# A change to a kernel

A Trainium2 kernel in raw Bass. Each change is traced through the code before it is run; then its result is given, and at the end why.

## The inputs

From the reference program:

~~~python
D_MODEL = 1024
BATCH = 1
SEQ = 512
DEPTH = 1
DEC_BATCH = 8
DEC_SEQ = 8
PAST_LEN = 4096
PAGE_SIZE = 128
HEAD_DIM = 64
N_HEADS_A = 8
WIDTH_A = N_HEADS_A * HEAD_DIM
MOBA_BLOCK = 256
MOBA_TOPK = 3
Q_CHUNK = 128
N_HEADS_B = 8
WIDTH_B = N_HEADS_B * HEAD_DIM
D_DECAY_LORA = 64
D_AAA_LORA = 64
D_GATE_LORA = 128
RWKV_PROJ = 3 * WIDTH_B + D_DECAY_LORA + D_AAA_LORA + D_GATE_LORA
PROJ_W = 3 * WIDTH_A + RWKV_PROJ + 2 * D_MODEL
D_FF = 2816
CONV_W = 3
RMS_EPS = 1e-6
GN_EPS = 64e-5
SPLIT_IN = (WIDTH_A, 2 * WIDTH_A, 3 * WIDTH_A, 3 * WIDTH_A + RWKV_PROJ)
SPLIT_B = (WIDTH_B, 2 * WIDTH_B, 3 * WIDTH_B, 3 * WIDTH_B + D_DECAY_LORA, 3 * WIDTH_B + D_DECAY_LORA + D_AAA_LORA)
kernel_name = 'hybrid_moba_rwkv7_convffn_step'
~~~

The reference program's inputs, by name, type and shape:

~~~text
x_prompt: float32 [1, 512, 1024]
x_sample: float32 [8, 8, 1024]
cache_k: float32 [1, 320, 128, 8, 64]
cache_v: float32 [1, 320, 128, 8, 64]
page_table: int32 [8, 32]
state_wkv: float32 [1, 8, 8, 64, 64]
state_tshift: float32 [1, 8, 1792]
state_conv: float32 [1, 8, 2, 5632]
ln1_g: float32 [1, 1024]
w_in: float32 [1, 1024, 5376]
w_br_a: float32 [1, 512, 1024]
mu: float32 [1, 1792]
w0: float32 [1, 512]
w2: float32 [1, 64, 512]
a0: float32 [1, 512]
a2: float32 [1, 64, 512]
g2: float32 [1, 128, 512]
k_k: float32 [1, 512]
k_a: float32 [1, 512]
r_k: float32 [1, 8, 64]
lnx_g: float32 [1, 512]
lnx_b: float32 [1, 512]
w_br_b: float32 [1, 512, 1024]
w_o: float32 [1, 1024, 1024]
ln2_g: float32 [1, 1024]
w_up: float32 [1, 1024, 5632]
conv_w: float32 [1, 3, 5632]
conv_b: float32 [1, 5632]
w_down: float32 [1, 2816, 1024]
lnf_g: float32 [1024]
~~~

## The kernel

This version passes the check below. Parts that the changes do not touch are left out, as marked.

~~~python
from contextlib import ExitStack
import numpy as np
import concourse.bass as bass
from concourse import mybir
F32 = mybir.dt.float32
F32R = mybir.dt.float32r
I32 = mybir.dt.int32
ALU = mybir.AluOpType
ACT = mybir.ActivationFunctionType
AX = mybir.AxisListType
P = 128
D = 1024
KT = D // P
SEQ = 512
DB, DT = 8, 8
NS = DB * DT
T = SEQ + NS
HALF = T // 2
HD = 64
HP = 4
WA = 512
NPB = 1792 // P
NG = D // P
# ... lines 24 to 30 left out
PAIRS = DB // 2
PER = NBLK + 1
STEPS = PAIRS * PER
# ... lines 34 to 37 left out
SAMPLE_POS = 7
CHUNK_STAGES = 17
# ... lines 40 to 44 left out
C = 64
NCH = SEQ // C
# ... lines 47 to 56 left out
W_GATE = 26
W_OUT = W_GATE + 3 * NG
# ... lines 59 to 68 left out
CV = {}
# ... lines 70 to 120 left out
class Line:
    def __init__(self, eng, sem, base=0):
        self.eng, self.sem, self.base, self.n = eng, sem, base, 0
    def did(self, ins):
        ins.then_inc(self.sem, 1)
        self.n += 1
        return ins
    def settle(self):
        self.eng.wait_ge(self.sem, self.base + self.n)
# ... lines 130 to 160 left out
def layout():
# ... lines 162 to 164 left out
    for i in range(STEPS):
        for part in range(4):
            now += ((5, 2)[i % PER == 0], 0, (12, 4)[i % PER == 0] + (12, 3)[(i + 1) % PER == 0], 0)[part]
            for _ in range(1 + part % 2):
                k = a // 3 % 4 + 1
                if part % 2 and a < 3 * UNITS and (i, part) not in unit_at and unit_free <= now + 5 and 48 * a <= 3 * UNITS * (i + 1):
                    if (i, part) in chunk_at:
# ... lines 172 to 175 left out
                    unit_at[i, part] = a
# ... lines 177 to 179 left out
                elif n < STAGES and (i, part) not in chunk_at and chunk_free <= now + (5 if last_unit is None else 8) and now + weight_of(n)[0] / 2 <= 40 + 16.5 * (4 * i + part + 1):
                    if n >= SAMPLE_POS * CHUNK_STAGES + 8 and (last_unit is None or i < last_unit + 4):
# ... lines 182 to 185 left out
                    chunk_at[i, part] = n
                    n += 1
    assert n == STAGES and a == 3 * UNITS, (n, a)
    return chunk_at, unit_at
CHUNK_AT, UNIT_AT = layout()
LAST_UNIT = max(i for i, part in UNIT_AT)
SAMPLE_END = max(i for (i, part), n in CHUNK_AT.items() if n < SAMPLE_POS * CHUNK_STAGES + SAMPLE_STAGES)
# ... lines 193 to 210 stand in the diff
          yT, kT_out, v_out, vs_out, wkvp, tsh_out, conv_out, wkvs):
    ctx = ExitStack()
    with ctx:
        with nc.sbuf_tensor("below_ptab", [P, ARENA], F32), nc.sbuf_tensor("ptab", [1, DB * NPG], I32) as ptab:
            pass
        placed = [0]
        def view(at, *shape, dtype=F32):
            placed[0] += 1
            n = int(np.prod(shape))
            assert at + n <= ARENA and at % ALIGN == 0, (at, n)
            with ExitStack() as scope:
                if at:
                    scope.enter_context(nc.sbuf_tensor(f"before{placed[0]}", [P, at], F32))
                v = scope.enter_context(nc.sbuf_tensor(f"buffer{placed[0]}_at{at}", [P, n], dtype))[:, :]
            if len(shape) == 2:
                return v.rearrange("p (a b) -> p a b", a=shape[0])
            if len(shape) == 3:
                return v.rearrange("p (a b c) -> p a b c", a=shape[0], b=shape[1])
            return v
        def split_view(at, *shape):
            return view(at, *shape, dtype=F32R)
        xh, xl = split_view(37760, KT, T), split_view(4608, KT, T)
        xh1 = split_view(17920, KT, T)
# ... lines 234 to 239 stand in the diff
        wlg = [split_view(27392 + 1024 * i, KT, P) for i in range(4)]
        oah, oal = split_view(4608, HP, T), split_view(13312, HP, T)
        ybh, ybl = split_view(6912, HP, T), split_view(15616, HP, T)
        mh, ml = split_view(22528, KT, T), split_view(17920, KT, T)
        wuh = [split_view(13312 + 1024 * i, KT, P) for i in range(2)]
        hhl = split_view(18176, NF, T)
        WD_AT = (15360, 9216, 10624, 12032)
        wdh = [split_view(a, KH, P) for a in (16768, 37760, 39168, 40576)]
        wdl = [split_view(a, KH, P) for a in WD_AT]
        ps = ctx.enter_context(nc.psum_tensor("ps", [P, 8, 512], F32))
# ... lines 250 to 259 left out
        yb = view(15616, HP, T)
        ub = [view(13312 + 600 * i, 600) for i in range(2)]
        df = view(13312 + 1200, 600)
# ... lines 263 to 269 stand in the diff
        vp = view(2304, 4, WA)
        vsm = view(42368, WA)
        rw = view(25088, 20, T)
        R, K, V, AL, BE = (rw[:, 4 * i:4 * i + 4, :] for i in range(5))
        wad = view(36608, T)
        gd = view(36608 + T, T)
        aa = view(37760, 2, HP, C)
        mm1 = view(38272, 2, HP, C)
        mkv = view(38784, 2, HP, C)
        bk = view(39296, 2, HP, C)
        tt = view(39808, 2, HP, C)
        amt = view(40320, LEVELS - 1, HP, C)
        xx = view(41600, HP, C)
        ww = view(41856, HP, C)
        uu = view(42112, HP, C)
# ... lines 285 to 299 left out
        w2a2, g2 = lo[:, 0:WA], lo[:, WA:2 * WA]
# ... lines 301 to 335 left out
        ident, ones, bones, causal = (cst[:, CV[n]:CV[n] + P] for n in ("ident", "ones", "bones", "causal"))
        geps = cst[:, CV["geps"]:CV["geps"] + 1]
        spread = cst[:, CV["spread"]:CV["spread"] + P]
# ... lines 339 to 353 left out
        def mone(name, at=0):
            a = CV[name] + at
            return cst[:, a:a + 64].rearrange("p (o b) -> p o b", o=1).to_broadcast([P, HP, C])
        def pcol(name, i):
            if isinstance(i, int):
                return pv[:, PV[name] + i:PV[name] + i + 1]
            return pv[:, bass.ds(i + PV[name], 1)]
# ... lines 361 to 366 left out
        def pair(b):
            return ps[:, 2 * b:2 * b + 2, 0:HALF]
        def lin(a):
            return a.rearrange("p (h n) -> p h n", h=2)
        def lin3(a):
            return a.rearrange("p o (h n) -> p (o h) n", h=2)
        def q4(bank, j=0):
            return ps[:, bank, 256 * j:256 * j + 256].rearrange("p (a b) -> p a b", a=HP)
        def q8(bank):
            return ps[:, bank, :].rearrange("p (c a b) -> p c a b", c=2, a=HP)
        def two_banks():
# ... lines 378 to 383 stand in the diff
            for hp in range(HP):
                for half in range(2):
                    yield hp, slice(64 * half, 64 * half + 64)
# ... lines 387 to 389 left out
        w_a, w_g, w_u, w_d = sems("w_in", 4), sems("w_gate", 3), sems("w_up", 4), sems("w_down", 4)
        w_hi, w_lo, xh_ready, xs_even, xs_odd, hh_hi, hh_lo, yb_split, oa_split, st_stored = (sem(n) for n in (
# ... lines 392 to 403 left out
        ch_g, ch_ev, ch_amt, ch_x, ch_xe, ch_d, ch_te, ch_w, ch_we, ch_u, ch_ue, ch_y, ch_ye, ch_s, st_ready = (sem(n) for n in (
            "c_gram", "c_gram_out", "c_levels", "c_x", "c_x_out", "c_d", "c_t", "c_w", "c_w_out", "c_u", "c_u_out",
            "c_y", "c_y_out", "c_s", "state_ready"))
        ss_ex, ss_w, ss_we, ss_u, ss_ue, ss_y, ss_s, ss_st = (sem(n) for n in (
            "ss_exp", "ss_w", "ss_w_out", "ss_u", "ss_u_out", "ss_y", "ss_s", "ss_state"))
        sa_q, sa_lg, sa_lo, sa_gs, sa_ex, sa_tp, sa_tc, sa_pv, sa_oe, sa_m, sa_w, sa_ob, sa_ot, sa_oo = (sem(n) for n in (
            "s_q", "s_logits", "s_lowest", "s_gate_sum", "s_exp", "s_transposed", "s_pt", "s_pv", "s_o_out", "s_least", "s_weights",
            "s_o", "s_ot", "s_oa"))
        gn_mm, gn_dev, gn_sq, gn_rt, gn_nm, gn_aff, gn_out, yb_hi = (sem(n) for n in (
            "gn_mm", "gn_deviation", "gn_sq", "gn_rt", "gn_normed", "gn_affine", "gn_out", "yb_hi"))
        ga_mm, m_done, ga_sig, gn_rc = sem("gate_mm"), sem("m_done"), sem("gate_sigmoid"), sem("gn_inverse")
        ga_free = sems("gate_free", 4)
        o_mm, h_done = sem("o_mm"), sem("h_done")
# ... lines 417 to 424 left out
        def _(e):
            def w_tile(n):
# ... lines 427 to 430 left out
                e.dma_start(wr[n % 4], w_in[IN_ORDER[n]]).then_inc(w_a[n % 4], 16)
# ... lines 432 to 466 left out
            for f in range(FILLS):
# ... lines 468 to 472 left out
                elif f == STATES_OUT:
                    e.wait_ge(ss_st, HP)
# ... lines 475 to 478 left out
                elif f == GATES_IN:
                    e.wait_ge(st_ready, NCH + 1)
                    e.dma_start(wkvp, st[:, :, :].rearrange("p a b -> p (a b)")).then_inc(st_stored, 16)
                    for s in range(2):
                        e.dma_start(wrg[s], w_in[26 + 8 * s]).then_inc(w_g[s], 16)
                    e.dma_start(wrg[2], w_br[0]).then_inc(w_g[2], 16)
                fill(f)
# ... lines 486 to 505 stand in the diff
                        e.wait_ge(o_mm, (1, 6, 6, 1)[s])
                    else:
                        e.wait_ge(up_mm, it * 4 + (s - 3))
                    e.dma_start(wr[s], tile_of(w_up, it * 2 + (s // 2 + NF * (s % 2)))).then_inc(w_u[s], 16)
            up_tiles(0)
            e.wait_ge(o_mm, KT)
# ... lines 512 to 527 left out
            e.wait_ge(st_stored, 16)
            e.wait_ge(stored, 16 * N_STORES)
        @block.tensor
        def _(e):
# ... lines 532 to 537 left out
            def halves_of(b):
                return [(ps[:, 2 * b + h, 0:HALF], slice(h * HALF, (h + 1) * HALF)) for h in range(2)]
            def padded_of(b):
                return [(ps[:, 2 * b, 0:256], slice(0, 256)), (ps[:, 2 * b + 1, 0:320], slice(256, T))]
            def project(outs, w, act, nk, done, k0=0, start=True, stop=True, a0=0, act_ready=None):
                for k in range(nk):
                    if act_ready is not None:
                        act_ready(a0 + k)
                    i = split_product(outs, (w[0][:, k0 + k, :], w[1][:, k0 + k, :]), (row_of(act[0], a0 + k), row_of(act[1], a0 + k)),
                                      start and k == 0, stop and k == nk - 1)
                i.then_inc(done, 1)
# ... lines 549 to 675 left out
            def gram(n, k):
# ... lines 677 to 680 left out
                if k == 0 and n:
                    e.wait_ge(ch_ye, n - (n > SAMPLE_POS))
                if k == 2:
                    e.wait_ge(st_ready, n + 1 - (n > SAMPLE_POS))
                if k == 0 and n == SAMPLE_POS + 1:
                    e.wait_ge(ss_st, HP)
# ... lines 687 to 711 left out
            def chunk_w(c):
                e.wait_ge(st_ready, c + 1)
                sA = AL[:, :, cols_of(c)]
                for a in range(2):
                    cols = slice(a * C, (a + 1) * C)
# ... lines 717 to 729 left out
            def chunk_y(c):
# ... lines 731 to 739 left out
                for a in range(2):
                    cols = slice(a * C, (a + 1) * C)
# ... lines 742 to 757 left out
            def sample_w(hp):
                if hp == 0:
                    e.wait_ge(s_s0, 16)
                cols = slice(hp * C, (hp + 1) * C)
# ... lines 762 to 774 left out
            def sample_y(hp):
                e.wait_ge(ss_ue, 1)
                cols = slice(hp * C, (hp + 1) * C)
# ... lines 778 to 786 left out
            def sample_s(hp):
                exu, exv = (ex[2], ex[3]) if hp % 2 == 0 else (ex[0], ex[1])
                e.wait_ge(ss_ex, 2 * HP + hp + 1)
                if hp >= 2:
                    e.wait_ge(ss_st, hp - 1)
# ... lines 792 to 859 left out
            def out_turn(p):
                e.wait_ge(sa_ob, p + 1)
                e.wait_ge(sa_oe, min(STEPS, PER * (p + 1) + 12))
                e.transpose(ps[:, 6, 0:P], acc[0], ident).then_inc(sa_ot, 1)
            def chunk_stage(n):
# ... lines 865 to 869 left out
                elif k < 4:
                    gram(number(c), k)
                elif k < 14:
# ... lines 873 to 917 stand in the diff
                if k0 == 0:
                    e.wait_ge(w_lo, W_GATE + gate_tile(c, s) + 1)
# ... lines 920 to 926 stand in the diff
                    i = split_product(halves_of(s), (wh[s][:, k, :], wlg[s][:, k, :]), (xh[:, k, :], xlg[:, k, :]), k == 0, k == KT - 1)
                if k1 == KT:
                    i.then_inc(ga_mm, 1)
            qk_step(0)
            for i in range(STEPS):
                if i:
                    turn_step(i)
                chunk_stage(CHUNK_AT.get((i, 0)))
                end_work(i, 0)
                attention(UNIT_AT.get((i, 1)))
                chunk_stage(CHUNK_AT.get((i, 1)))
# ... lines 938 to 940 left out
                if i + 1 < STEPS:
                    qk_step(i + 1)
                chunk_stage(CHUNK_AT.get((i, 2)))
# ... lines 944 to 947 left out
                chunk_stage(CHUNK_AT.get((i, 3)))
            def branches(c):
                e.wait_ge(w_lo, W_GATE + gate_tile(c, 2) + 1)
                for s, act in ((3, (ybh, ybl)), (2, (oah, oal))):
                    if c:
                        e.wait_ge(ga_free[s], c)
                    else:
# ... lines 955 to 961 stand in the diff
                    if c == 0:
                        out_turn(PAIRS - 1)
                    gate_part(c + 1, 1, 0, KT)
                branches(c)
            for i in range(KT):
                e.wait_ge(w_lo, W_OUT + i + 1)
                if i == 0:
                    e.wait_ge(ga_free[0], NG)
                elif i < 3:
# ... lines 971 to 977 stand in the diff
                e.wait_ge(w_lo, W_UP + q + 1)
                if q < 3:
                    e.wait_ge(h_done, (7, 8, 6)[q])
# ... lines 981 to 984 left out
                project(padded_of(s), (wuh[s % 2], wl[s]), xs, KT, up_mm, act_ready=xn_split(2) if q == 0 else None)
                if q == 0:
                    e.wait_ge(ga_free[3], NG)
                    square_sums(1)
            for i, (c, h) in enumerate(HALVES):
# ... lines 990 to 995 left out
                project(halves_of(c % 3), (wdh[i % 4], wdl[i % 4]), (hhh, hhl), KH, dn_mm, start=(h == 0), stop=(h == 1),
# ... lines 997 to 1000 left out
        def _(e):
            def square_part(n, k):
                if k >= 3:
                    e.wait_ge(sq_sum, 6 * n + k - 2)
                e.activation(sqs[n][k % 2] if k else sqa[n], (x if n else x0)[:, k, :], ACT.Square).then_inc(sq_ready, 1)
            def root(n):
                e.wait_ge(ms_ready, n + 1)
                e.activation(rs, rs, ACT.Sqrt).then_inc(rt_ready, 1)
            def w_split(hi, raw, arrived, n):
                e.wait_ge(arrived, n)
                e.activation(hi[:, :, :], raw, ACT.Copy).then_inc(w_hi, 1)
# ... lines 1012 to 1017 left out
            for k in range(KT):
                e.wait_ge(s_x[k // 2], 16)
                e.activation(xh1[:, k, :], x0[:, k, :], ACT.Copy, scale=pcol("ln1", k)).then_inc(xh_ready, 1)
# ... lines 1021 to 1029 left out
            def lora_out(hp):
                for w, (dst, name) in enumerate(((AL, "w0"), (BE, "a0"))):
                    e.wait_ge(pr_w, 2 * hp + w + 1)
                    e.activation(lin(dst[:, hp, :]), pair(2 + w), ACT.Sigmoid, bias=pcol(name, hp)).then_inc(pr_sig, 1)
            def decays(hp):
# ... lines 1035 to 1038 left out
                e.activation(f, BE[:, hp, :], ACT.Identity, bias=omka[:, hp:hp + 1], scale=pcol("ka", hp)).then_inc(pr_exp, 1)
# ... lines 1040 to 1043 left out
                e.activation(total, total, ACT.Exp, scale=EM05).then_inc(pr_exp, 1)
            for m_ in range(NR + NQ):
# ... lines 1046 to 1051 left out
                elif 2 <= m_ < 6:
                    e.wait_ge(xm_done, m_)
                    e.activation(tmp[m_ - 2], K[:, m_ - 2, :], ACT.Square, scale=pcol("kk", m_ - 2)).then_inc(pr_sq, 1)
# ... lines 1055 to 1058 left out
                elif m_ == 7:
                    e.wait_ge(pr_mx, 1)
                    e.activation(knr, knr, ACT.Sqrt).then_inc(pr_rt, 1)
# ... lines 1062 to 1095 left out
            def weights(p):
                e.wait_ge(sa_m, p + 1)
                e.activation(wt, bm, ACT.Exp, bias=sc[:, 0:1], scale=-1.0).then_inc(sa_w, 1)
            def pt_out(i):
# ... lines 1100 to 1102 left out
                if i % PER == 0:
                    for s in range(2):
                        mine = slice(16 * s, 16 * s + 16)
# ... lines 1106 to 1111 left out
            def chunk_copies(n):
# ... lines 1113 to 1117 left out
                    e.activation(xx[:, :, :], q4(0), ACT.Copy).then_inc(ch_xe, 1)
                elif c is not None and k == 14:
                    e.wait_ge(ch_w, c + 1)
                    e.activation(by_bank(ww), two_banks(), ACT.Copy).then_inc(ch_we, 1)
# ... lines 1122 to 1142 stand in the diff
                    for k in range(2 * (i - LAST_CHUNK) - 2, 2 * (i - LAST_CHUNK)):
                        e.activation(xh[:, k, :], x[:, k, :], ACT.Copy, scale=pcol("ln1", k)).then_inc(xh_ready, 1)
# ... lines 1145 to 1159 stand in the diff
            exp_step(0)
            for i in range(STEPS):
                pt_out(i)
                attention(UNIT_AT.get((i - 1, 3)))
                chunk_copies(CHUNK_AT.get((i, 0)))
                end_work(i, 0)
                chunk_copies(CHUNK_AT.get((i, 1)))
                attention(UNIT_AT.get((i, 1)))
                o_out(i)
                if i + 1 < STEPS:
                    exp_step(i + 1)
                chunk_copies(CHUNK_AT.get((i, 2)))
                end_work(i, 2)
                chunk_copies(CHUNK_AT.get((i, 3)))
                if i > PER and i % PER == 2:
                    weights(i // PER - 1)
            weights(PAIRS - 1)
            def gate_sigmoid(c, s):
                e.wait_ge(ga_free[s], c + 1)
                e.activation(gt[c % 2][s], gt[c % 2][s], ACT.Sigmoid).then_inc(ga_sig, 1)
            for c in range(NG):
                for s in range(2):
# ... lines 1182 to 1199 stand in the diff
            h_out(KT - 3)
            h_out(KT - 2)
            w_split(wuh[1], wr[1], w_u[1], 16)
            h_out(KT - 1)
# ... lines 1204 to 1207 left out
            for q in range(2 * NF):
# ... lines 1209 to 1214 left out
                e.activation(cc[s], cu[s][:, 2:594], ACT.Identity, bias=pcol("cb", col), scale=pcol("cw2", col)).then_inc(up_c0, 1)
                n = q + 2
                if n < 2 * NF:
                    w_split(wuh[n % 2], wr[n % 4], w_u[n % 4], 16 * (n // 4 + 1))
                else:
                    w_split(wdh[n - 2 * NF], wd[n - 2 * NF], w_d[n - 2 * NF], 16)
# ... lines 1221 to 1236 left out
        def _(e):
            def w_split(n, lo, raw, hi):
                e.wait_ge(w_hi, n + 1)
                e.tensor_tensor(lo[:, :, :], raw, hi[:, :, :], ALU.subtract).then_inc(w_lo, 1)
# ... lines 1241 to 1245 left out
            def square_sum(n, k):
# ... lines 1247 to 1249 left out
                e.tensor_tensor(sqa[n], sqa[n], sqs[n][k % 2], ALU.add).then_inc(sq_sum, 1)
# ... lines 1251 to 1253 left out
            def decayed(hp):
# ... lines 1255 to 1259 left out
                e.tensor_tensor(R[:, hp, :], R[:, hp, :], up_to, ALU.mult).then_inc(pr_r, 1)
# ... lines 1261 to 1278 left out
                    e.wait_ge(ch_x, products(chunk_of(n)))
                for l in range(LEVELS - 1):
                    i = e.tensor_tensor(amt[:, l, :, :], aa[:, 1, :, :], mone("lvl", 128 + 64 * l), ALU.mult)
                i.then_inc(ch_amt, 1)
# ... lines 1283 to 1292 stand in the diff
            square_sum(1, KT - 3)
            square_sum(1, KT - 2)
            w_split(W_UP + 1, wl[1], wr[1], wuh[1])
            e.wait_ge(o_mm, KT)
# ... lines 1297 to 1300 left out
            for q in range(2 * NF):
# ... lines 1302 to 1311 left out
                if n < 2 * NF:
                    w_split(W_UP + n, wl[n % 4], wr[n % 4], wuh[n % 2])
# ... lines 1314 to 1321 left out
        def _(e):
# ... lines 1323 to 1350 left out
            for k in range(1, KT - 1):
# ... lines 1352 to 1354 left out
                e.tensor_tensor(sqa[0], sqa[0], sqs[0][k % 2], ALU.add).then_inc(sq_sum, 1)
# ... lines 1356 to 1361 left out
            for j in range(2):
                cols = slice(256 * j, 256 * j + 256)
                for t4 in range(5):
                    bank = ((0, 1, 2, 3, 4), (6, 7, 0, 1, 2))[j][t4]
                    e.wait_ge(v_tile, 5 * j + t4 + 1)
                    if t4 < 4:
                        e.tensor_scalar(vp[:, t4, cols], ps[:, bank, 0:256], rsc[:, t4:t4 + 1], None, ALU.mult).then_inc(v_evac, 1)
                    else:
# ... lines 1370 to 1372 left out
                        e.tensor_copy(vsm[0:NS, cols], d).then_inc(v_evac, 1)
            SH = 2
            e.wait_ge(s_c1, 64)
            def shift(m_, dst):
# ... lines 1377 to 1387 left out
                e.scalar_tensor_tensor(out=dst[:, SEQ:T].rearrange("p (b n) -> p b n", b=DB),
                                       in0=df[:, 513:585].rearrange("p (b n) -> p b n", b=DB)[:, :, 0:8], scalar=mu,
                                       in1=u[:, 514:586].rearrange("p (b n) -> p b n", b=DB)[:, :, 0:8],
                                       op0=ALU.mult, op1=ALU.add).then_inc(xm_done, 1)
# ... lines 1392 to 1435 left out
            for m_ in range(NR + NQ):
# ... lines 1437 to 1440 left out
                else:
# ... lines 1442 to 1448 left out
                    else:
                        e.tensor_tensor(lin(kf[:, c - HP, :]), pair(m_ % 2), lin(rs), ALU.mult).then_inc(qk_out, 1)
                if m_ == 6:
                    e.wait_ge(pr_ss, 1)
                    e.tensor_scalar(lin(knr), pair(2), 1e-24, None, ALU.max).then_inc(pr_mx, 1)
                elif m_ == 8:
                    e.wait_ge(pr_rt, 1)
                    e.reciprocal(knr, knr).then_inc(pr_rc, 1)
# ... lines 1457 to 1480 left out
            e.sem_inc(st_ready, 1)
            e.sem_inc(pr_done, 1)
            def gram_out(n, k):
                masks = ("ms0", "ms1") if n == SAMPLE_POS else ("mp0", "mp1")
                e.wait_ge(ch_g, n * 4 + (k + 1))
                if k == 0:
# ... lines 1487 to 1493 left out
                    e.tensor_tensor(tt[:, :, :, :], tt[:, :, :, :], mpair("eye2"), ALU.add).then_inc(ch_te, 1)
# ... lines 1495 to 1501 left out
            def d_out(c, l):
                e.wait_ge(ch_d, products(c) + (l + 1))
                e.tensor_tensor(tt[:, :, :, :], tt[:, :, :, :], q8(2), ALU.add).then_inc(ch_te, 1)
# ... lines 1505 to 1509 left out
            def new_state(hp):
# ... lines 1511 to 1514 left out
                e.tensor_tensor(s0[:, hp, :, :], s0[:, hp, :, :],
                                lc[:, hp, 8:16].rearrange("p (b o) -> p b o", o=1).to_broadcast([P, DB, C]), ALU.mult).then_inc(ss_st, 1)
# ... lines 1517 to 1563 left out
            def low_step(i):
                p, j = i // PER, i % PER
                e.wait_ge(sa_lg, i + 1)
                if j == 0:
                    d = ps[:, 7, 0:NS]
                    e.tensor_tensor(d, d, cst[:, CV["newm"] + p * NS:CV["newm"] + (p + 1) * NS], ALU.add).then_inc(sa_gs, 1)
# ... lines 1570 to 1573 left out
            def gate_step(i):
                p, j = i // PER, i % PER
                if j:
                    e.wait_ge(sa_ex, i + 1)
                    e.tensor_reduce(gsum[p % 2][:, j - 1:j], ps[:, 7, 0:BLK], AX.X, ALU.add).then_inc(sa_gs, 1)
# ... lines 1579 to 1609 left out
            def combine(p, blocks):
# ... lines 1611 to 1621 left out
                if blocks[-1] == PER - 1:
                    e.wait_ge(own["acc"], (p + 1) * PER)
                    e.tensor_tensor(acc[0], acc[0], acc[1], ALU.add).then_inc(sa_ob, 1)
            def o_rows(p):
                e.wait_ge(sa_ot, p + 1)
# ... lines 1627 to 1633 left out
            def chunk_out(n):
# ... lines 1635 to 1644 left out
                elif k == 16:
                    e.wait_ge(ch_y, c + 1)
                    e.tensor_copy(by_bank(R[:, :, cols_of(c)]), two_banks()).then_inc(ch_ye, 1)
# ... lines 1648 to 1650 left out
                    e.tensor_tensor(st[:, :, :], st[:, :, :], lc[:, :, c:c + 1].to_broadcast([P, HP, C]), ALU.mult).then_inc(st_ready, 1)
# ... lines 1652 to 1659 left out
            def att_norm(u):
# ... lines 1661 to 1663 left out
                la.did(e.reciprocal(rin[:, j:j + 2], rsm[:, j:j + 2]))
                la.settle()
# ... lines 1666 to 1676 left out
                    att_max(a // 3)
                elif a % 3 == 2:
                    att_out(a // 3)
            def att_second(a):
# ... lines 1681 to 1717 stand in the diff
                    e.wait_ge(oa_hi, 1)
                    e.tensor_tensor(oal[:, :, 0:SEQ], oa[:, :, 0:SEQ], oah[:, :, 0:SEQ], ALU.subtract).then_inc(oa_split, 1)
                if (i, part) == (STEPS - 1, 0):
                    for hp in range(HP):
                        e.wait_ge(yb_hi, hp + 1)
                        e.tensor_tensor(ybl[:, hp, :], yb[:, hp, :], ybh[:, hp, :], ALU.subtract).then_inc(yb_split, 1)
                if (i, part) == (STEPS - 1, 2):
                    e.wait_ge(sa_pv, STEPS - 1)
                    gate_out(0, 0)
            def gate_out(c, s):
                e.wait_ge(ga_mm, gate_products(c, s))
                e.tensor_tensor(lin(gt[c % 2][s]), pair(s), lin(rs), ALU.mult).then_inc(ga_free[s], 1)
            low_step(0)
            for i in range(STEPS):
                p, j = i // PER - 1, i % PER
                att_second(UNIT_AT.get((i - 1, 3)))
                chunk_out(CHUNK_AT.get((i, 0)))
                end_work(i, 0)
                att_first(UNIT_AT.get((i, 1)))
                chunk_out(CHUNK_AT.get((i, 1)))
                if i + 1 < STEPS:
# ... lines 1739 to 1764 left out
            e.wait_ge(sa_oo, PAIRS + 1)
# ... lines 1766 to 1768 left out
            for c in range(NG):
# ... lines 1770 to 1773 left out
                for s, g in ((3, g1), (2, g0)):
                    e.wait_ge(ga_sig, 2 * c + s - 1)
                    e.wait_ge(ga_mm, gate_products(c, s))
                    e.tensor_tensor(lin(g), lin(g), pair(s), ALU.mult).then_inc(ga_free[s], 1)
# ... lines 1778 to 1784 left out
                e.tensor_tensor(ml[:, c, :], m[:, c, :], mh[:, c, :], ALU.subtract).then_inc(m_done, 1)
# ... lines 1786 to 1789 left out
            for c in range(KT):
                e.wait_ge(o_mm, c + 1)
                e.tensor_tensor(lin(x[:, c, :]), lin(x[:, c, :]), pair(c % 3), ALU.add).then_inc(h_done, 1)
# ... lines 1793 to 1807 left out
            def taps(q):
# ... lines 1809 to 1815 left out
                e.scalar_tensor_tensor(out=cc[s], in0=cu[s][:, 0:592], scalar=pcol("cw0", col), in1=cc[s],
                                       op0=ALU.mult, op1=ALU.add).then_inc(up_cv, 1)
# ... lines 1818 to 1837 left out
            for c in range(KT):
                e.wait_ge(dn_mm, finished[c])
                e.tensor_tensor(lin(x[:, c, :]), lin(x[:, c, :]), pair(c % 3), ALU.add).then_inc(y_done, 1)
# ... lines 1841 to 1849 left out
    def tiles(w, nk, cols=None):
# ... lines 1851 to 1869 left out
        "w_in": tiles(a["w_in"][0], KT),
        "w_br": np.concatenate([tiles(a["w_br_a"][0], HP), tiles(a["w_br_b"][0], HP)], axis=2),
        "w_o": tiles(a["w_o"][0], KT),
# ... lines 1873 to 1899 left out
~~~

## The check

Each version is built for the chip and then run in the instruction-level simulator with its race detector on. The run must end, and the outputs must be finite and agree with the reference within bounds. A version can fail by a data race, a semaphore race, a deadlock, NaN or inf, wrong values, a read of memory that it has not written, or a refusal by the build. The simulator fills memory that was never written with NaN and refuses most reads of bytes that still belong to an earlier tile.

## Change 1, to the kernel above

~~~diff
--- before.py
+++ after.py
@@ -193,18 +193,19 @@
 LAST_CHUNK = max(i for i, part in CHUNK_AT)
 def fill_behind(i):
     return next(f for f in range(FILLS) if fill_step(f) - RING >= i)
-GN_AT = {(LAST_CHUNK + 1 + k // 2, 2 * (k % 2)): k for k in range(9)}
+EARLY_T = (NCH - 1) * C
+LATE_T = T - EARLY_T
+EARLY_AT = {(max(i for (i, part), n in CHUNK_AT.items() if n < SAMPLE_POS * CHUNK_STAGES) + 1 + k, 2): k for k in range(10)}
+LATE_AT = {(LAST_CHUNK + 1 + k // 2, 2 * (k % 2)): k for k in range(7)}
 STATES_IN, STATES_OUT, X_IN, GATES_IN = (fill_behind(i + 1) for i in (LAST_UNIT, SAMPLE_END, SAMPLE_END + 1, LAST_CHUNK))
-GATE_AT = {(STEPS - 3, 0): (0, 0, 1), (STEPS - 3, 2): (0, 1, 4), (STEPS - 2, 0): (0, 4, 5), (STEPS - 2, 2): (0, 5, 8), (STEPS - 1, 0): (1, 0, 1),
-           (STEPS - 1, 2): (1, 1, 8)}
+GATE_AT = {(STEPS - 4, 2): (0, 0, 3), (STEPS - 3, 0): (0, 3, 4), (STEPS - 3, 2): (0, 4, 7), (STEPS - 2, 0): (0, 7, 8), (STEPS - 2, 2): (1, 0, 3),
+           (STEPS - 1, 0): (1, 3, 4), (STEPS - 1, 2): (1, 4, 8)}
 def gate_products(c, s):
     if s < 2:
         return 4 * c - 1 + s if c else 1 + s
     return 4 * c + (8 - s if c + 1 < NG else 6 - s)
 def gate_tile(c, s):
-    if s < 2:
-        return (s, 3 + s)[c] if c < 2 else 3 * c - 1 + s
-    return min(3 * c + 4, 3 * NG - 1) if c else 2
+    return 3 * c + s
 def unit_of(u):
     return u // 4, u % 4
 def build(nc, xin, kvcache, pages, s0t, sshift, sconv, pvec, consts, lora, w_in, w_br, w_o, w_up, w_down,
@@ -234,6 +235,9 @@
         wh1 = [split_view(22528 + 1024 * i, KT, P) for i in range(2)]
         wl = [split_view(9216 + 1024 * i, KT, P) for i in range(4)]
         wh = [split_view(a, KT, P) for i, a in enumerate((42368, 43392, 10368))]
+        wbh = [wh[2], split_view(36608, KT, P)]
+        wbl = [split_view(a, KT, P) for a in (29440, 30464)]
+        wrb = [view(a, KT, P) for a in (29440, 30464)]
         wvh = [view(25088 + 2048 * i, 2, KT, P, dtype=F32R) for i in range(2)]
         wvl = [view(9216 + 2048 * i, 2, KT, P, dtype=F32R) for i in range(2)]
         xlg = split_view(32000, KT, T)
@@ -263,7 +267,7 @@
         qf, kf = view(13312, HP, T), view(0, HP, T)
         tmp = [view(37760 + T * i, T) for i in range(8)]
         knr = view(43392, T)
-        dsq = [view(34304 + T * i, T) for i in range(4)]
+        dsq = view(34304, HP, T)
         wrg = [view(27392 + 1024 * i, KT, P) for i in range(4)]
         s0 = view(0, HP, DB, 64)
         ex = [view(2048 + 512 * i, DB, 64) for i in range(4)]
@@ -378,6 +382,8 @@
             return ps[:, 0:2, 0:2 * C].rearrange("p b (a n) -> p b a n", a=2)
         def by_bank(a):
             return a.rearrange("p (a b) n -> p b a n", b=2)
+        def late(bank):
+            return ps[:, bank, 0:HP * LATE_T].rearrange("p (a n) -> p a n", a=HP)
         def cols_of(c):
             return slice(SEQ, T) if c is None else slice(c * C, (c + 1) * C)
         def heads():
@@ -486,20 +492,19 @@
                 if f == 2:
                     e.wait_ge(qk_out, 2 * HP)
                     e.dma_start(kT_out, kf[:, :, :]).then_inc(k_stored, 16)
-            for c in range(1, NG + 1):
-                if c < NG:
-                    for s in range(2):
-                        e.wait_ge(ga_mm, gate_products(c - 1, s))
-                        e.dma_start(wrg[s], w_in[c + (26 + 8 * s)]).then_inc(w_g[s], 16)
+            for c in range(1, NG):
+                for s in range(2):
+                    e.wait_ge(ga_mm, gate_products(c - 1, s))
+                    e.dma_start(wrg[s], w_in[c + (26 + 8 * s)]).then_inc(w_g[s], 16)
                 if c > 1:
                     e.wait_ge(ga_mm, gate_products(c - 2, 2))
-                    e.dma_start(wrg[2], w_br[c - 1]).then_inc(w_g[2], 16)
+                e.dma_start(wrb[c % 2], w_br[c]).then_inc(w_g[2], 16)
             for i in range(KT):
-                if i in (1, 2, 3):
-                    e.wait_ge(ga_mm, gate_products(NG - 1, i - 1))
+                if i < 4:
+                    e.wait_ge(ga_mm, gate_products(*((NG - 1, 0), (NG - 1, 1), (NG - 2, 2), (NG - 1, 2))[i]))
                 elif i >= 4:
                     e.wait_ge(o_mm, i - 3)
-                e.dma_start(wrg[(i + 3) % 4], w_o[i]).then_inc(w_a[(i + 3) % 4], 16)
+                e.dma_start(wrg[i % 4], w_o[i]).then_inc(w_a[i % 4], 16)
             def up_tiles(it):
                 for s in range(4):
                     if it == 0:
@@ -873,45 +878,65 @@
                     (level_x, level_d)[k % 2](c, (k - 4) // 2)
                 else:
                     (chunk_w, chunk_u, chunk_y)[k - 14](c)
-            def head_sums(hp, w, act):
-                for h in range(2):
-                    i = e.matmul(ps[:, 2 * (hp % 2) + h, 0:HALF], w, act[:, h * HALF:(h + 1) * HALF], start=True, stop=True)
-                i.then_inc(gn_mm, 1)
-            def group_norm(k):
+            def early_sums(hp, w, act):
+                e.matmul(ps[:, 3 + hp % 2, 0:EARLY_T], w, act[:, 0:EARLY_T], start=True, stop=True).then_inc(gn_mm, 1)
+            def early_norm(k):
                 pair_ = range(2 * (k % 2), 2 * (k % 2) + 2)
                 if k < 2:
-                    e.wait_ge(ch_ye, NCH)
-                    e.wait_ge(ss_st, HP)
-                    e.wait_ge(st_ready, NCH + 1)
+                    e.wait_ge(ch_ye, NCH - 1)
                     e.wait_ge(at_oe, UNITS)
                     for hp in pair_:
                         if k:
                             e.wait_ge(gn_dev, hp - 1)
-                        head_sums(hp, bones, R[:, hp, :])
-                elif k == 2:
+                        early_sums(hp, bones, R[:, hp, :])
+                elif k == 3:
                     e.wait_ge(gn_sq, HP)
                     for hp in range(HP):
-                        for h in range(2):
-                            i = e.matmul(ps[32 * hp:32 * hp + 32, h, 0:HALF], bones[:, 48:80], dsq[hp][:, h * HALF:(h + 1) * HALF],
-                                         start=True, stop=True)
+                        i = e.matmul(ps[32 * hp:32 * hp + 32, 3, 0:EARLY_T], bones[:, 48:80], dsq[:, hp, 0:EARLY_T], start=True, stop=True)
                     i.then_inc(gn_mm, 1)
-                elif k in (4, 5):
+                elif k in (6, 7):
                     e.wait_ge(gn_rc, 2)
                     for hp in pair_:
-                        if k == 5:
+                        if k == 7:
                             e.wait_ge(gn_nm, hp - 1)
                         r = slice(32 * hp, 32 * hp + 32)
-                        head_sums(hp, spread[r, :], knr[r, :])
-                elif k in (6, 7):
+                        early_sums(hp, spread[r, :], knr[r, :])
+                elif k in (8, 9):
                     for hp in pair_:
-                        if k == 6:
+                        if k == 8:
                             e.wait_ge(gn_nm, hp + 3)
                         else:
                             e.wait_ge(gn_out, hp - 1)
-                        head_sums(hp, g2[:, hp * P:(hp + 1) * P], gd)
+                        early_sums(hp, g2[:, hp * P:(hp + 1) * P], gd)
+            def late_norm(k):
+                if k == 0:
+                    e.wait_ge(ch_ye, NCH)
+                    e.wait_ge(ss_st, HP)
+                    e.wait_ge(st_ready, NCH + 1)
+                    e.wait_ge(gn_out, HP)
+                    for hp in range(HP):
+                        i = e.matmul(late(3)[:, hp, :], bones, R[:, hp, EARLY_T:T], start=True, stop=True)
+                    i.then_inc(gn_mm, 1)
+                elif k == 2:
+                    e.wait_ge(gn_sq, HP + 1)
+                    for hp in range(HP):
+                        i = e.matmul(ps[32 * hp:32 * hp + 32, 4, 0:LATE_T], bones[:, 48:80], dsq[:, hp, EARLY_T:T], start=True, stop=True)
+                    i.then_inc(gn_mm, 1)
+                elif k == 4:
+                    e.wait_ge(gn_rc, 3)
+                    for hp in range(HP):
+                        r = slice(32 * hp, 32 * hp + 32)
+                        i = e.matmul(ps[:, hp, 0:LATE_T], spread[r, :], knr[r, EARLY_T:T], start=True, stop=True)
+                    i.then_inc(gn_mm, 1)
+                elif k == 5:
+                    for hp in range(HP):
+                        i = e.matmul(late(4)[:, hp, :], g2[:, hp * P:(hp + 1) * P], gd[:, EARLY_T:T], start=True, stop=True)
+                    i.then_inc(gn_mm, 1)
             def end_work(i, part):
-                if (i, part) in GN_AT:
-                    group_norm(GN_AT[i, part])
+                if (i, part) in EARLY_AT:
+                    early_norm(EARLY_AT[i, part])
+                if (i, part) in LATE_AT:
+                    late_norm(LATE_AT[i, part])
                 if (i, part) in GATE_AT:
                     gate_part(0, *GATE_AT[i, part])
             def gate_part(c, s, k0, k1):
@@ -920,7 +945,7 @@
                     if c:
                         e.wait_ge(ga_free[s], c)
                     else:
-                        e.wait_ge(gn_out, s + 3)
+                        e.wait_ge(gn_nm, HP + 1)
                 for k in range(k0, k1):
                     if c == 0 and s == 0:
                         xn_split(1)(k)
@@ -955,7 +980,7 @@
                         e.wait_ge((oa_split, yb_split)[s - 2], (2, HP)[s - 2])
                         if s == 3:
                             e.wait_ge(sa_oo, PAIRS + 1)
-                    project(halves_of(s), (wh[2], wlg[2]), act, HP, ga_mm, k0=HP * (s - 2))
+                    project(halves_of(s), (wbh[c % 2], wbl[c % 2]), act, HP, ga_mm, k0=HP * (s - 2))
             for c in range(NG):
                 if c + 1 < NG:
                     gate_part(c + 1, 0, 0, KT)
@@ -971,7 +996,7 @@
                     e.wait_ge(ga_free[i], NG)
                 else:
                     e.wait_ge(h_done, i - 2)
-                project(halves_of(i % 3), (wh[i % 3], wlg[(i + 3) % 4]), (mh, ml), KT, o_mm,
+                project(halves_of(i % 3), (wh[i % 3], wlg[i % 4]), (mh, ml), KT, o_mm,
                         act_ready=(lambda k: e.wait_ge(m_done, k + 1)) if i == 0 else None)
             for q in range(2 * NF):
                 s = q % 4
@@ -1122,21 +1147,36 @@
                 elif c is not None and k == 15:
                     e.wait_ge(ch_u, c + 1)
                     e.activation(uu[:, :, :], q4(2), ACT.Copy).then_inc(ch_ue, 1)
-            def group_norm(k):
+            def early_norm(k):
                 if k == 2:
                     for hp in range(HP):
                         e.wait_ge(gn_dev, hp + 1)
-                        e.activation(dsq[hp], R[:, hp, :], ACT.Square).then_inc(gn_sq, 1)
+                        e.activation(dsq[:, hp, 0:EARLY_T], R[:, hp, 0:EARLY_T], ACT.Square).then_inc(gn_sq, 1)
                 elif k == 3:
                     e.wait_ge(gn_mm, HP + 1)
-                    e.activation(lin(knr), pair(0), ACT.Sqrt, bias=geps, scale=1.0 / HD).then_inc(gn_rt, 1)
-                elif k in (6, 7):
-                    for hp in range(2 * (k % 2), 2 * (k % 2) + 2):
+                    e.activation(knr[:, 0:EARLY_T], ps[:, 3, 0:EARLY_T], ACT.Sqrt, bias=geps, scale=1.0 / HD).then_inc(gn_rt, 1)
+                elif k in (7, 8):
+                    for hp in range(2 * (k - 7), 2 * (k - 7) + 2):
                         e.wait_ge(gn_nm, hp + 1)
-                        e.activation(R[:, hp, :], R[:, hp, :], ACT.Identity, bias=pcol("lb", hp), scale=pcol("lg", hp)).then_inc(gn_aff, 1)
+                        e.activation(R[:, hp, 0:EARLY_T], R[:, hp, 0:EARLY_T], ACT.Identity, bias=pcol("lb", hp),
+                                     scale=pcol("lg", hp)).then_inc(gn_aff, 1)
+            def late_norm(k):
+                if k == 1:
+                    e.wait_ge(gn_dev, HP + 1)
+                    e.activation(dsq[:, :, EARLY_T:T], R[:, :, EARLY_T:T], ACT.Square).then_inc(gn_sq, 1)
+                elif k == 2:
+                    e.wait_ge(gn_mm, 3 * HP + 3)
+                    e.activation(knr[:, EARLY_T:T], ps[:, 4, 0:LATE_T], ACT.Sqrt, bias=geps, scale=1.0 / HD).then_inc(gn_rt, 1)
+                elif k == 5:
+                    e.wait_ge(gn_nm, HP + 1)
+                    for hp in range(HP):
+                        e.activation(R[:, hp, EARLY_T:T], R[:, hp, EARLY_T:T], ACT.Identity, bias=pcol("lb", hp),
+                                     scale=pcol("lg", hp)).then_inc(gn_aff, 1)
             def end_work(i, part):
-                if (i, part) in GN_AT:
-                    group_norm(GN_AT[i, part])
+                if (i, part) in EARLY_AT:
+                    early_norm(EARLY_AT[i, part])
+                if (i, part) in LATE_AT:
+                    late_norm(LATE_AT[i, part])
                 if part == 2 and LAST_CHUNK < i <= LAST_CHUNK + KT // 2:
                     e.wait_ge(s_x[0], 32)
                     e.wait_ge(st_ready, NCH + 1)
@@ -1145,15 +1185,15 @@
                 if part == 2 and i in (STEPS - 5, STEPS - 4):
                     s = i - STEPS + 5
                     if s:
-                        e.wait_ge(gn_mm, 2 * HP + 1)
+                        e.wait_ge(gn_mm, 3 * HP + 4)
                     w_split(wh[s], wrg[s], w_g[s], 16)
                 if (i, part) == (STEPS - 3, 2):
                     e.wait_ge(sa_pv, STEPS - 2)
                     e.activation(oah[:, :, 0:SEQ], oa[:, :, 0:SEQ], ACT.Copy).then_inc(oa_hi, 1)
                 if (i, part) == (STEPS - 2, 2):
                     e.wait_ge(sa_pv, STEPS - 1)
+                    e.wait_ge(gn_out, HP + 1)
                     for hp in range(HP):
-                        e.wait_ge(gn_out, hp + 1)
                         e.activation(ybh[:, hp, :], yb[:, hp, :], ACT.Copy).then_inc(yb_hi, 1)
                 if (i, part) == (STEPS - 1, 0):
                     w_split(wh[2], wrg[2], w_g[2], 16)
@@ -1182,18 +1222,21 @@
                     gate_sigmoid(c, s)
                     if c + 1 < NG:
                         w_split(wh[s], wrg[s], w_g[s], 16 * (c + 2))
-                if c:
-                    w_split(wh[2], wrg[2], w_g[2], 16 * (c + 1))
+                if c == 0:
+                    e.wait_ge(sa_ot, PAIRS)
+                    e.wait_ge(st_stored, 16)
+                if c + 1 < NG:
+                    w_split(wbh[(c + 1) % 2], wrb[(c + 1) % 2], w_g[2], 16 * (c + 2))
             def h_out(c):
                 e.wait_ge(h_done, c + 1)
                 e.activation(xh[:, c, :], x[:, c, :], ACT.Copy, scale=pcol("ln2", c)).then_inc(xh_ready, 1)
                 square_part(1, c)
             for i in range(KT):
                 if i < 3:
-                    e.wait_ge(ga_mm, gate_products(NG - 1, i))
+                    e.wait_ge(ga_mm, gate_products(*((NG - 1, 0), (NG - 1, 1), (NG - 2, 2))[i]))
                 else:
                     e.wait_ge(o_mm, i - 2)
-                w_split(wh[i % 3], wrg[(i + 3) % 4], w_a[(i + 3) % 4], 16 * (i // 4 + 1 + (7, 7, 6, 6)[(i + 3) % 4]))
+                w_split(wh[i % 3], wrg[i % 4], w_a[i % 4], 16 * (i // 4 + 1 + (7, 7, 6, 6)[i % 4]))
                 if i >= 3:
                     h_out(i - 3)
             w_split(wuh[0], wr[0], w_u[0], 16)
@@ -1283,10 +1326,13 @@
             for n in range(NCH + 1):
                 stage(n)
             for n in range(3 * NG):
-                s = next(s for s in range(3) if n in [gate_tile(c, s) for c in range(NG)])
-                w_split(W_GATE + n, wlg[s], wrg[s], wh[s])
+                c, s = n // 3, n % 3
+                if s < 2:
+                    w_split(W_GATE + n, wlg[s], wrg[s], wh[s])
+                else:
+                    w_split(W_GATE + n, wbl[c % 2], wrb[c % 2], wbh[c % 2])
             for i in range(KT):
-                w_split(W_OUT + i, wlg[(i + 3) % 4], wrg[(i + 3) % 4], wh[i % 3])
+                w_split(W_OUT + i, wlg[i % 4], wrg[i % 4], wh[i % 3])
                 if i >= 4:
                     square_sum(1, i - 3)
             w_split(W_UP, wl[0], wr[0], wuh[0])
@@ -1681,37 +1727,55 @@
                 if a is not None and a % 3 == 0:
                     att_norm(a // 3)
             gl = Line(e, own["gn"])
-            def group_norm(k):
+            def early_norm(k):
                 pair_ = range(2 * (k % 2), 2 * (k % 2) + 2)
                 if k < 2:
                     for hp in pair_:
                         e.wait_ge(gn_mm, hp + 1)
-                        e.scalar_tensor_tensor(out=lin(R[:, hp, :]), in0=pair(hp % 2), scalar=-1.0 / HD, in1=lin(R[:, hp, :]),
-                                               op0=ALU.mult, op1=ALU.add).then_inc(gn_dev, 1)
-                elif k == 3:
+                        e.scalar_tensor_tensor(out=R[:, hp, 0:EARLY_T], in0=ps[:, 3 + hp % 2, 0:EARLY_T], scalar=-1.0 / HD,
+                                               in1=R[:, hp, 0:EARLY_T], op0=ALU.mult, op1=ALU.add).then_inc(gn_dev, 1)
+                elif k in (4, 5):
                     e.wait_ge(gn_rt, 1)
-                    for h in range(2):
-                        cols = slice(h * HALF, (h + 1) * HALF)
-                        e.reciprocal(knr[:, cols], knr[:, cols]).then_inc(gn_rc, 1)
-                elif k in (5, 6):
-                    for hp in range(2 * (k - 5), 2 * (k - 5) + 2):
+                    cols = slice((k - 4) * (EARLY_T // 2), (k - 3) * (EARLY_T // 2))
+                    e.reciprocal(knr[:, cols], knr[:, cols]).then_inc(gn_rc, 1)
+                elif k in (6, 7):
+                    for hp in pair_:
                         e.wait_ge(gn_mm, HP + 2 + hp)
-                        e.tensor_tensor(lin(R[:, hp, :]), lin(R[:, hp, :]), pair(hp % 2), ALU.mult).then_inc(gn_nm, 1)
-                elif k in (7, 8):
-                    for hp in range(2 * (k - 7), 2 * (k - 7) + 2):
+                        e.tensor_tensor(R[:, hp, 0:EARLY_T], R[:, hp, 0:EARLY_T], ps[:, 3 + hp % 2, 0:EARLY_T], ALU.mult).then_inc(gn_nm, 1)
+                elif k in (8, 9):
+                    for hp in pair_:
                         e.wait_ge(gn_aff, hp + 1)
-                        gl.did(e.tensor_tensor(R[:, hp, :], R[:, hp, :], yb[:, hp, :], ALU.add))
+                        gl.did(e.tensor_tensor(R[:, hp, 0:EARLY_T], R[:, hp, 0:EARLY_T], yb[:, hp, 0:EARLY_T], ALU.add))
                         gl.settle()
                         e.wait_ge(gn_mm, 2 * HP + 2 + hp)
-                        e.tensor_tensor(lin(yb[:, hp, :]), lin(R[:, hp, :]), pair(hp % 2), ALU.mult).then_inc(gn_out, 1)
+                        e.tensor_tensor(yb[:, hp, 0:EARLY_T], R[:, hp, 0:EARLY_T], ps[:, 3 + hp % 2, 0:EARLY_T], ALU.mult).then_inc(gn_out, 1)
+            def late_norm(k):
+                if k == 0:
+                    e.wait_ge(gn_mm, 3 * HP + 2)
+                    e.scalar_tensor_tensor(out=R[:, :, EARLY_T:T], in0=late(3), scalar=-1.0 / HD, in1=R[:, :, EARLY_T:T],
+                                           op0=ALU.mult, op1=ALU.add).then_inc(gn_dev, 1)
+                elif k == 3:
+                    e.wait_ge(gn_rt, 2)
+                    e.reciprocal(knr[:, EARLY_T:T], knr[:, EARLY_T:T]).then_inc(gn_rc, 1)
+                elif k == 4:
+                    e.wait_ge(gn_mm, 3 * HP + 4)
+                    e.tensor_tensor(R[:, :, EARLY_T:T], R[:, :, EARLY_T:T], ps[:, 0:4, 0:LATE_T], ALU.mult).then_inc(gn_nm, 1)
+                elif k == 6:
+                    e.wait_ge(gn_aff, 2 * HP)
+                    gl.did(e.tensor_tensor(R[:, :, EARLY_T:T], R[:, :, EARLY_T:T], yb[:, :, EARLY_T:T], ALU.add))
+                    gl.settle()
+                    e.wait_ge(gn_mm, 3 * HP + 5)
+                    e.tensor_tensor(yb[:, :, EARLY_T:T], R[:, :, EARLY_T:T], late(4), ALU.mult).then_inc(gn_out, 1)
             def end_work(i, part):
-                if (i, part) in GN_AT:
-                    group_norm(GN_AT[i, part])
+                if (i, part) in EARLY_AT:
+                    early_norm(EARLY_AT[i, part])
+                if (i, part) in LATE_AT:
+                    late_norm(LATE_AT[i, part])
                 if part == 2 and LAST_CHUNK < i <= LAST_CHUNK + KT // 2:
                     for k in range(2 * (i - LAST_CHUNK) - 2, 2 * (i - LAST_CHUNK)):
                         e.wait_ge(xh_ready, KT + k + 1)
                         if k == 4:
-                            e.wait_ge(gn_mm, HP + 1)
+                            e.wait_ge(gn_mm, 3 * HP + 3)
                         e.scalar_tensor_tensor(out=xlg[:, k, :], in0=x[:, k, :], scalar=pcol("ln1", k), in1=xh[:, k, :],
                                                op0=ALU.mult, op1=ALU.subtract).then_inc((xs_even, xs_odd)[k % 2], 1)
                 if (i, part) == (STEPS - 2, 0):
~~~

### Trace

**Step 1, the hunks in order.**
- Schedule: GN_AT is split into EARLY_AT (10 entries, part 2) and LATE_AT (7). GATE_AT starts at STEPS-4. gate_tile becomes 3c+s.
- Views: wbh, wbl, wrb double-buffer the branch weights; dsq becomes one [4, T] view; `late(bank)` is added.
- Sync queue: wrb[c % 2] is loaded on w_g[2]; w_o slots become i % 4 with new waits.
- PE: early_norm on banks 3 and 4, late_norm on banks 0 to 4; the gate waits on gn_nm; branches use wbh/wbl.
- ACT: matching norm stages, wh[1] wait 3HP+4, ybh wait gn_out HP+1, new branch splits, w_o splits.
- Engine that writes w_lo: gate tiles and w_o follow the new slots.
- DVE: matching norm stages, with the xlg wait raised to 3HP+3.

**Step 2, shapes.** T = 576, EARLY_T = 448, LATE_T = 128. `late(bank)` holds 4*128 = 512 fp32, exactly one 2 KiB bank. An early product has 448 columns, one bank. The late DVE multiply reads `ps[:, 0:4, 0:LATE_T]` as its one PSUM input, with R in SBUF, which is a legal pair.

**Step 3, gn_mm counts.** Early sums give 1 to 4, squares 5, spread 6 to 9, gate products 10 to 13. Late gives 14, 15, 16, 17. The waits are HP+1 = 5, HP+2+hp = 6..9, 2HP+2+hp = 10..13, then 14, 15, 16, 17. All agree.

**Step 4, PSUM reuse in the norm.** Does hp 2 overwrite bank 3 under a reader? k=1 waits gn_dev 1, k=7 waits gn_nm 1, k=9 waits gn_out 1. The squares wait gn_sq 4, which follows gn_dev 4. Spread waits gn_rc 2, after the ACT root read bank 3. Late k=5 rewrites bank 4 after PE waited gn_rc 3, which follows ACT's read of bank 4. Row tiles: late spread puts the four row tiles in banks 0 to 3, one each; early ones that share bank 3 are separated by gn_nm. Column tiles in one bank are allowed. Gate s=0 takes banks 0,1 and s=1 takes 2,3; both wait `gn_nm, HP + 1`, after DVE read banks 0 to 3. Closed.

**Step 5, dsq over BE.** dsq is 34304..36608 and BE is rw+16*576 = 34304..36608, with the same row shape. The early write touches columns 0:448 only. The last chunk uses 448:512 and the sample 512:576. The early write waits gn_dev, which follows a PE product issued after chunk 6's PE work, and PE matmuls complete in order. The late columns are written after gn_mm 14, behind ch_ye, ss_st and st_ready. xlg row 4 starts at 34304 and waits gn_mm 15, after the late squares are read. These are ordered.

**Step 6, knr, gd.** knr is 43392..43968, inside wh[1]. The s=1 split waits gn_mm 16, the last reader of knr. wbh[1] is 36608..37632, over wad and gd; ACT has already waited gn_out 5, after the last gd product. The late affine waits gn_nm 5 and the late add waits gn_aff 8: four early plus four late.

**Step 7, schedule.** Can PE block at early k=0 on `at_oe, UNITS` before the last unit is issued, or at late k=0 on gn_out before early k=9? The numbers behind layout() are left out, so E > LAST_UNIT and E+9 before LAST_CHUNK+1 cannot be computed. Stages from 127 on are held until four steps after the last unit, which makes the second plausible. The sample's banks are in omitted lines too; a clash with banks 3 or 4 stays open.

**Step 8, ga_mm.** PE order: (0,0)=1, (0,1)=2, (1,0)=3, (1,1)=4, branches(0) s=3 → 5, s=2 → 6, (2,0)=7. gate_products gives the same. The last are (7,0)=27, (7,1)=28, (6,2)=30, (7,2)=32. w_o i=2 reuses wrb[0] (tile 6) after 30 and i=3 reuses wrb[1] (tile 7) after 32. wh[2] = wbh[0] at i=2 waits 30. Slot i+4 loads after o_mm i+1, so w_a stays ordered. These are sound.

**Step 9, wrb data.** wrb[0] = 29440, wrb[1] = 30464, the old wrg[2] and wrg[3]. Load c goes in after ga_mm(c-2, 2), which read wbl[c % 2]. The bytes are protected. Load 1 enters the V region after st_ready reached NCH+1, so that is closed too.

**Step 10, w_g[2].** Both slots increment one semaphore: `e.dma_start(wrb[c % 2], w_br[c]).then_inc(w_g[2], 16)`. Load 0 brings 16, load 1 should bring 32, load 2 brings 48. ACT in c=0 waits 16*2 = 32 before splitting wrb[1].
Load 1 is issued after ga_mm 2. Load 2 is issued after ga_mm 3, 4 and then 6. Does ga_mm 6 imply that load 1 has landed? gate_part(1,0) needs W_GATE+4 and gate_part(1,1) needs W_GATE+5. Tile (1,2) is number 5 and would need W_GATE+6. branches(0) needs `W_GATE + gate_tile(c, 2) + 1` = W_GATE+3, plus oa_split, yb_split, sa_oo. None depends on load 1. The raw load waits on no semaphore of load 1 either.
So loads 1 and 2 can both be in flight on w_g[2], and "≥ 32" can be met by part of each.

**Step 11, does queue order rescue it?** The Trainium skill's DMA page says completion is not FIFO per issuing engine, and that two DMAs in flight sharing one semaphore can pass a wait early; it asks for one semaphore per in-flight slot. Both loads leave the sync queue, so issue order alone gives nothing.
A middle trip: load 5 is issued after ga_mm(3,2) = 18. PE then has needed tile (3,2), and gates of c=4 up to tile number 13. Tile (4,2) is number 14, so load 4 may still be flying while ACT waits 16*5 = 80. The same gap recurs. In the old code the next load waited for the product that consumed the previous one, so only one was ever outstanding.

**Step 12, weighing.** The norm arithmetic, views and banks close as far as printed. The shared w_g[2] is a structural ambiguity in happens-before order, independent of timing, so a detector should meet it. A deadlock from the hidden schedule or a sample bank clash is possible but unsupported. The forecast is a semaphore race on w_g[2] around loads 1 and 2.

Verdict before the run: it fails with a semaphore race (chance of passing: 24 in 100).

### Result

The version read memory that it had not written, or went out of bounds.

~~~text
RuntimeError: Attempt to read data for sbuf tensor buffer16_at29440 (id: 39) accessed memory that's potentially conflicting with
  - buffer73_at29440 (line 225, 
~~~

## Trying a fix

The message, cut after "line 225", says a read of buffer16_at29440 met bytes of buffer73_at29440. Counting `view` calls, buffer16 is `wrb[0]`; buffer73 is likely `wrg[2]`, at 27392 + 2*1024 = 29440. GATES_IN loads `w_br[0]` into `wrg[2]`, and the first ACT split reads `wrg[2]`, but the new line `w_split(W_GATE + n, wbl[c % 2], wrb[c % 2], wbh[c % 2])` reads the bytes as `wrb[0]`, never written under that name. Load and first split must use `wrb[0]`, as loads 2, 4 and 6 do. Step 10's fault is mended too: load 1 is not ordered behind the wait for load 0. Odd loads move to `w_a[3]`, idle between `w_in` and `w_o`, since the build has no semaphore to spare.

~~~diff
--- before.py
+++ after.py
@@ -488,5 +488,5 @@
                     for s in range(2):
                         e.dma_start(wrg[s], w_in[26 + 8 * s]).then_inc(w_g[s], 16)
-                    e.dma_start(wrg[2], w_br[0]).then_inc(w_g[2], 16)
+                    e.dma_start(wrb[0], w_br[0]).then_inc(w_g[2], 16)
                 fill(f)
                 if f == 2:
@@ -499,5 +499,5 @@
                 if c > 1:
                     e.wait_ge(ga_mm, gate_products(c - 2, 2))
-                e.dma_start(wrb[c % 2], w_br[c]).then_inc(w_g[2], 16)
+                e.dma_start(wrb[c % 2], w_br[c]).then_inc((w_g[2], w_a[3])[c % 2], 16)
             for i in range(KT):
                 if i < 4:
@@ -1197,5 +1197,5 @@
                         e.activation(ybh[:, hp, :], yb[:, hp, :], ACT.Copy).then_inc(yb_hi, 1)
                 if (i, part) == (STEPS - 1, 0):
-                    w_split(wh[2], wrg[2], w_g[2], 16)
+                    w_split(wh[2], wrb[0], w_g[2], 16)
             exp_step(0)
             for i in range(STEPS):
@@ -1227,5 +1227,5 @@
                     e.wait_ge(st_stored, 16)
                 if c + 1 < NG:
-                    w_split(wbh[(c + 1) % 2], wrb[(c + 1) % 2], w_g[2], 16 * (c + 2))
+                    w_split(wbh[(c + 1) % 2], wrb[(c + 1) % 2], (w_g[2], w_a[3])[(c + 1) % 2], 16 * ((c + 1) // 2 + 1 + 6 * ((c + 1) % 2)))
             def h_out(c):
                 e.wait_ge(h_done, c + 1)
@@ -1237,5 +1237,5 @@
                 else:
                     e.wait_ge(o_mm, i - 2)
-                w_split(wh[i % 3], wrg[i % 4], w_a[i % 4], 16 * (i // 4 + 1 + (7, 7, 6, 6)[i % 4]))
+                w_split(wh[i % 3], wrg[i % 4], w_a[i % 4], 16 * (i // 4 + 1 + (7, 7, 6, 10)[i % 4]))
                 if i >= 3:
                     h_out(i - 3)
~~~

Branch tiles are written and read as `wrb`. On `w_a[3]`, six `w_in` loads give 96, tiles 1, 3, 5 and 7 wait for 112, 128, 144 and 160, and `w_o` for 176 and 192. Load c + 2 follows `ga_mm` of branches(c), hence the wait for load c; `w_o` tile 3 follows the product of tile 7. No semaphore is added. A left-out use of `w_a[3]`, or a hidden overlap under `wbh[1]`, remains the risk in the untested gate loop. Chance of passing: 76 in 100.

The patched version passed the check.

The run confirms that nothing is refused any more and that the outputs agree; it was not on a chip. The `wrb[0]` edits end the refusal with both slots kept. They leave every address and wait as it was, so these edits alone would end the refusal and change nothing on a chip. "Must use `wrb[0]`" is too strict: a `w_lo` split that read tile 0 as `wrg[2]` would match the load as well. The `w_a[3]` edits were not tested alone. "The build has no semaphore to spare" rests on no printed line. That load 1 is not ordered behind the wait for load 0 is likely but not shown, because PE and sync lines are left out. It is also not the pair of step 10, which names loads 1 and 2.

## Why change 1 failed

The rule is the check's own: it "refuses most reads of bytes that still belong to an earlier tile". The second name alone would not change what a chip reads: same address, same 4-byte layout, and the read waits on `w_hi`, which follows the wait on `w_g[2]`. Before the change the kernel loaded and read the tile as `wrg[2]` throughout.

The trace in hindsight. Step 9 left the fault out, though its argument about order holds. It noted "wrb[0] = 29440, wrb[1] = 30464, the old wrg[2] and wrg[3]" and concluded "The bytes are protected", testing order only. It assumed that a shared address suffices and never asked under which name tile 0 was written. Step 10 counted "Load 0 brings 16" without looking at its destination, in a line that the change left alone.

Steps 10 and 11 describe a second hazard that holds on paper: load 2 is issued after `ga_mm` 6, which does not require load 1 to have landed, and both raise `w_g[2]`. The run of the change stopped on the naming fault, so no run shows this one. The DMA page makes it a chip hazard. The patched version lacks it: odd loads raise `w_a[3]`, and from load 2 on each load waits for the product that used the tile two before it, which follows the wait for that tile's load. Step 12 was false in saying that the views "close as far as printed": it carried the gap of step 9 on, and so forecast this race and not the refusal, which is met on every schedule.

To carry over. When a change adds a second view over bytes already in use, list for each read the name under which those bytes were last written, starting with the first trip, whose load may sit in unchanged code outside the loop.
